# A change to a kernel

A Trainium2 kernel in raw Bass. Each change is traced through the code before it is run; then its result is given, and at the end why.

## The inputs

From the reference program:

~~~python
D_MODEL = 2048
BATCH = 1
SEQ = 128
DEPTH = 1
DEC_BATCH = 1
DEC_SEQ = 128
PAST_LEN = 128
GRID_W = 64
NORM_EPS = 1e-6
M_HEADS = 4
M_QK = 128
M_V = 256
M_CHUNK = 64
M_QK_W = M_HEADS * M_QK
M_V_W = M_HEADS * M_V
M_GATES = 4 * M_HEADS
A_HEADS = 16
A_KV = 4
A_GROUP = A_HEADS // A_KV
A_HD = 64
A_Q_W = A_HEADS * A_HD
A_KV_W = A_KV * A_HD
WINDOW = 128
ROPE_THETA = 10000.0
D_FF = 5632
N_MOD = 9
IN_SIZES = (M_QK_W, M_QK_W, M_V_W, M_V_W, M_GATES, A_Q_W, A_KV_W, A_KV_W, D_MODEL, D_MODEL)
IN_COLS = 2 * M_QK_W + 2 * M_V_W + M_GATES + A_Q_W + 2 * A_KV_W + 2 * D_MODEL
kernel_name = 'hybrid_mlstm_swa_flow_step'
~~~

The reference program's inputs, by name, type and shape:

~~~text
x_prompt: float32 [1, 128, 2048]
x_sample: float32 [1, 128, 2048]
cache_attn_k: float32 [1, 1, 128, 4, 64]
cache_attn_v: float32 [1, 1, 128, 4, 64]
state_mlstm_C: float32 [1, 1, 2, 4, 256, 128]
state_mlstm_n: float32 [1, 1, 2, 4, 128]
state_mlstm_m: float32 [1, 1, 2, 4]
c: float32 [1, 2048]
c_ctx: float32 [2048]
ada_w: float32 [1, 2048, 18432]
ada_b: float32 [1, 18432]
norm_ffn1_w: float32 [1, 2048]
ffn1_wi: float32 [1, 2048, 11264]
ffn1_wo: float32 [1, 5632, 2048]
norm_mix_w: float32 [1, 2048]
w_in: float32 [1, 2048, 8720]
mlstm_gate_b: float32 [1, 16]
mlstm_norm_w: float32 [1, 1024]
attn_q_norm_w: float32 [1, 64]
attn_k_norm_w: float32 [1, 64]
attn_sink: float32 [1, 16]
w_proj_m: float32 [1, 1024, 2048]
w_proj_a: float32 [1, 1024, 2048]
w_out: float32 [1, 2048, 2048]
norm_ffn2_w: float32 [1, 2048]
ffn2_wi: float32 [1, 2048, 11264]
ffn2_wo: float32 [1, 5632, 2048]
~~~

## The kernel

This version passes the check below. Parts that the changes do not touch are left out, as marked.

~~~python
from contextlib import ExitStack
import numpy as np
import concourse.bass as bass
from concourse import mybir
F32 = mybir.dt.float32
F32R = mybir.dt.float32r
ALU = mybir.AluOpType
ACT = mybir.ActivationFunctionType
AX = mybir.AxisListType
P = 128
D = 2048
KD = D // P
GROUPS = 2
CTX, LAT = 0, 1
TOK = GROUPS * P
CH = 512
NCH = D // CH
D_FF = 5632
FCH = D_FF // CH
MH, MQK, MV = 4, 128, 256
AH, AKV, HD = 16, 4, 64
NMOD = 9
EPS = 1e-6
GRID_W = 64
NEG = -3.0e38
# ... lines 26 to 34 left out
NG = 4 * MH
IN_GM = ZCH * CH + NG
U_F1 = 0
FFN_UNITS = 16 + (FCH - 1) * 24 + 8
U_IN = U_F1 + FFN_UNITS
# ... lines 40 to 46 left out
RAW, SPL = 4, 4
SH1, SC1, G1, SH2, SC2, G2, SH3, SC3, G3 = range(NMOD)
# ... lines 49 to 59 stand in the diff
    c = np.zeros((P, C_W), np.float32)
    s, t = np.arange(P)[:, None], np.arange(P)[None, :]
    c[:, C_ID:C_ID + P] = s == t
# ... lines 63 to 81 left out
        self.eng, self.sem, self.n = eng, sem, 0
    def __call__(self, *instructions):
        for ins in instructions:
# ... lines 85 to 87 left out
def build(nc, I, O):
    ctx = ExitStack()
    with ctx:
        def sem(name):
            return ctx.enter_context(nc.semaphore(name))
        def sems(name, n):
            return [sem(f"{name}{i}") for i in range(n)]
        BASE = (nc.sbuf_base + 63) // 64 * 64
        top = [BASE]
        def place(name, shape, dt=F32, at=None):
            if at is not None:
                top[0] = at
            size = 4 * int(np.prod(shape[1:]))
            t = nc.alloc_sbuf_tensor_at(name, shape, dt, offset=top[0])
            top[0] += (size + 31) // 32 * 32
            assert top[0] <= 229344, (name, top[0])
            return t
# ... lines 105 to 111 left out
        cst = place("cst", [P, C_W])
        adacols = place("adacols", [P, NMOD * KD, GROUPS])
        ctile = place("ctile", [P, KD, 32])
        normw = place("normw", [P, 3, KD])
        acol = place("acol", [P, KD, GROUPS])
# ... lines 117 to 123 stand in the diff
        acc = place("acc", [P, GROUPS, D])
        AFTER_ACC = top[0]
        ada_x = place("ada_x", [P, 2, 4, CH], at=SLOT)
# ... lines 127 to 132 left out
        Z = place("Z", [P, GROUPS, ZW], at=SLOT)
        SCR = top[0]
        ada_w_sb = place("ada_w_sb", [P, 4, 4, CH])
# ... lines 136 to 141 stand in the diff
        ada_bias = place("ada_bias", [P, 2, CH])
# ... lines 143 to 172 left out
        n0_rows = place("n0_rows", [2 * MH, P])
# ... lines 174 to 179 stand in the diff
        CT = place("CT", [P, 2 * MH, MV + 1], at=SCR + 16480)
        c_new = place("c_new", [P, 2, MH * 2, MQK], at=SCR + 16480)
        qkT = place("qkT", [P, 4, MH, P], at=SCR + 16480 + 8256)
# ... lines 183 to 189 left out
        kTz_lat = place("kTz_lat", [P, AKV, 2, 2 * P], at=SCR + 16480)
        qT = place("qT", [P, GROUPS, AH // 2, P], at=SCR + 16480 + 8256 + 2048)
        probT = place("probT", [P, 2, CH])
# ... lines 193 to 198 stand in the diff
        mix = place("mix", [P, GROUPS, D], at=SLOT + 16384)
        n_new = place("n_new", [2, MH * P], at=SCR + 16480 + 8256)
        ps = nc.alloc_psum_tensor("ps", [P, 8, CH], F32)
        gate_dram = nc.dram_tensor("gate_dram", (3, KD, GROUPS, P), F32).ap()
        ident = cst[:, C_ID:C_ID + P]
        raw_landed = sems("raw_landed", RAW)
        hi_ready, lo_ready, units_done = sem("hi_ready"), sem("lo_ready"), sem("units_done")
        cst_landed, rows_landed, x_landed = sem("cst_landed"), sem("rows_landed"), sem("x_landed")
# ... lines 207 to 213 stand in the diff
        gT_ps, gT_ready, ada_blk_ready, ada_T_done = sem("gT_ps"), sem("gT_ready"), sem("ada_blk_ready"), sem("ada_T_done")
        ctile_zeroed = sem("ctile_zeroed")
        bias_zeroed, xm_act, acol_ready = sem("bias_zeroed"), sem("xm_act"), sem("acol_ready")
# ... lines 217 to 219 left out
        norm_ps, xm_ready, xT_hi_ready, xT_lo_ready = sem("norm_ps"), sem("xm_ready"), sem("xT_hi_ready"), sem("xT_lo_ready")
# ... lines 221 to 259 left out
        def landed(c, q):
            if q > 1:
                return 16 * (c + 1)
            return 16 * (c + 1 - min(3, (c - 1) // 2 if c > 1 else 0)) if isinstance(c, int) else 16 * (c - 2)
# ... lines 264 to 269 left out
            def ada_load(n, tiles=range(4)):
                c = PRE_CHUNKS[n]
                if 0 in tiles:
                    at_least(sp, ada_rows_done, n - 1)
                    src = I["ada_b"][0:1, c * CH:(c + 1) * CH].broadcast_to([GROUPS, CH])
                    sp.dma_start(ada_bias[0:GROUPS, n % 2, :], src).then_inc(bias_landed[n % 2], 16)
                for q in tiles:
                    w = I["ada_w"][0].rearrange("(q k p) n -> q p k n", k=4, p=P)[q]
                    if n in (3, 5, 7) and q < 2:
                        at_least(sp, ada_used, 4 * n + q - 7 if n > 3 else 0)
                        sp.dma_start(ada_x[:, q, :, :], w[:, :, c * CH:(c + 1) * CH]).then_inc(ada_x_landed[q], 16)
                    else:
                        at_least(sp, ada_used, 4 * n + q - (7 if n in (4, 6, 8) and q < 2 else 3))
                        sp.dma_start(ada_w_sb[:, q, :, :], w[:, :, c * CH:(c + 1) * CH]).then_inc(ada_landed[q], 16)
# ... lines 284 to 354 left out
        def _(pool):
# ... lines 356 to 373 left out
            for d in range(2):
                pool.dma_start(m0_row[32 * d + MH:32 * d + 2 * MH, :],
                             I["state_mlstm_m"][0, 0, d].rearrange("(h a) -> h a", a=1)).then_inc(misc_landed, 16)
            def gate_load(r):
                for g in range(GROUPS):
                    row = gate_dram[r].rearrange("(a k) g p -> g a k p", a=1)[g]
                    pool.dma_start(gate_bc[:, g, :].rearrange("q (k p) -> q k p", p=P),
                                   row.broadcast_to([P, KD, P])).then_inc(gate_landed, 16)
            def gate_store(r, at):
                pool.dma_start(gate_dram[r].rearrange("k g p -> (k g) p"), gate_rows[:, at, :]).then_inc(gate_stored, 16)
# ... lines 384 to 386 left out
            pool.wait_ge(ada_used, 4 * (ADA_PRE + 2 * (FCH - 1)))
# ... lines 388 to 394 stand in the diff
            pool.dma_start(O["new_mlstm_m"][0, 0:1, 1, :], mt[0:1, 1, 0:MH]).then_inc(state_stored, 16)
# ... lines 396 to 405 left out
            chain = Chain(pool, pool_chain)
# ... lines 407 to 413 left out
            for h0, h1 in ((0, AH), (AH, HN)):
# ... lines 415 to 422 left out
                ins = pool.tensor_tensor(z, z, head_tmp[:, 0:n, :], ALU.add)
                if h0 == 0:
                    chain(ins)
            ins.then_inc(rope_done, 1)
# ... lines 427 to 430 left out
            pool.dma_start(m_normw[:], all_rows(I["mlstm_norm_w"], MH * MV)).then_inc(mnorm_landed, 16)
            pool.wait_ge(mnorm_landed, 16)
            for c in range(2):
                pool.wait_ge(z_copied, ZCH - 1 + c)
                zo = Z[:, :, ZO + c * CH:ZO + (c + 1) * CH]
                ins = pool.tensor_tensor(zo, zo, m_normw[:, c * CH:(c + 1) * CH].unsqueeze(1).to_broadcast([P, GROUPS, CH]), ALU.mult)
# ... lines 437 to 450 stand in the diff
        def _(pe):
            def ada_q(c, q):
# ... lines 453 to 457 left out
                else:
                    pe.wait_ge(ada_landed[q], landed(c, q))
# ... lines 460 to 463 left out
                mm.then_inc(ada_used, 1)
            def ada_acc(c):
                for q in range(4):
                    ada_q(c, q)
            def vec_direct(c):
                pe.wait_ge(ada_rows_done, c)
                pe.wait_ge(ada_landed[0], landed(c, 0))
# ... lines 471 to 487 stand in the diff
                for b in range(4):
                    mm = pe.matmul(ps[32 * b:32 * b + 32, 7, 0:P], cst[:, C_SEL:C_SEL + 32],
                                   ada_rows_sb[:, b * P:(b + 1) * P], start=True, stop=True)
                mm.then_inc(ada_sel_done, 1)
            def ada_T(c):
                pe.wait_ge(ada_blk_ready, c + 1)
                pe.transpose(ps[:, 7, P:2 * P], ada_rows_sb[:, 0:P], ident).then_inc(ada_T_done, 1)
# ... lines 495 to 532 left out
            def x_chunk(us, ux, banks, between=None, stage=None):
                for k in range(8):
                    if stage is not None:
                        pe.wait_ge(xT_lo_ready, 8 * stage + k + 1)
                        if k == 0:
                            pe.wait_ge(xm_act, 8 * stage + 1)
                    unit(us + k, ux, xT_hi, xT_lo, 2 * k, banks, k == 0, k == 7)
                    if between:
                        between(k)
# ... lines 542 to 546 left out
            def ffn(f, u0, stage):
# ... lines 548 to 664 left out
                def step(i, between=None, a=None):
                    ffn_in(i, u0 + 16, (i - 1) * 24, a)
                    ffn_out(i - 1, u0 + 32, (i - 1) * 24, between=between)
                    if a is not None:
                        pe.wait_ge(gate_rows_ready, i - 1)
                        ada_sel(a + 1)
                    h_transposes(i)
                if f == 0:
# ... lines 673 to 690 stand in the diff
                    gate_T((G3,))
                    step(FCH - 1)
                def end_between(n):
                    if n == 0:
# ... lines 695 to 702 stand in the diff
            ada_sel(0)
            ada_T(0)
# ... lines 705 to 710 left out
            pe.wait_ge(ada_cols_done, 2)
            norm0(range(7, 8))
# ... lines 713 to 730 stand in the diff
                    mm = pe.matmul(ps[0:2 * NG, 4, 0:TOK], wg[:, k, :, :].rearrange("p a n -> p (a n)"), xT[:, k, :],
                                   start=(k + half == 0), stop=(k == KD - 1 and half == 1))
# ... lines 733 to 748 left out
            def scan_T():
# ... lines 750 to 752 left out
                pe.transpose(ps[:, 4, 40:40 + 2 * MH], n0_rows[:], cst[0:2 * MH, C_ID:C_ID + 2 * MH]).then_inc(mT_ps, 1)
            def m_last():
                pe.wait_ge(m_ready, 1)
                for d in range(2):
                    last = (P - 1, 0)[d]
# ... lines 758 to 760 left out
            for v in range(16):
# ... lines 762 to 785 stand in the diff
                    m_last()
# ... lines 787 to 921 left out
            def mixed_T(j):
# ... lines 923 to 936 left out
                                          Z[:, g, o:o + P], ident)
# ... lines 938 to 944 stand in the diff
                    pe.wait_ge(z_copied, {8: 5, 16: 6, 32: 7}[b])
# ... lines 946 to 1007 left out
            for j in range(8):
# ... lines 1009 to 1011 left out
                if j == 4:
                    pe.wait_ge(gm_used, NCH)
                if j == 6:
                    pe.wait_ge(mix_ready, NCH)
# ... lines 1016 to 1020 left out
            for n in range(NCH):
                if n >= 2:
                    pe.wait_ge(x_updated, NCH + n - 1)
                for k in range(8 if n < NCH - 1 else 4):
# ... lines 1025 to 1030 stand in the diff
                if g == CTX:
# ... lines 1032 to 1035 left out
        def _(act):
            chain = Chain(act, act_chain)
            def split(us, ux):
                if isinstance(ux, int) and us + ux >= U_END:
                    return
                slot = (us // 2) % RAW
                if us % 2 == 0:
                    act.wait_ge(raw_landed[slot], 16 * (us // 2 // RAW + 1) + ux * 2)
                at_least(act, units_done, us + ux - SPL + 1)
                half = us % 2
                act.copy(w_hi[:, us % SPL, :, :], raw_w[:, slot, 2 * half:2 * half + 2, :]).then_inc(hi_ready, 1)
            def ada_load(c, par, tiles=range(4), macs=None):
                src = I["ada_b"][0:1, bass.ds(c * CH, CH)].broadcast_to([GROUPS, CH])
                if 0 in tiles:
                    at_least(act, ada_rows_done, c - 1)
                    act.dma_start(ada_bias[0:GROUPS, par, :], src).then_inc(bias_landed[par], 16)
                for q in tiles:
                    w = I["ada_w"][0].rearrange("(q k p) n -> q p k n", k=4, p=P)[q]
                    if macs is None:
                        at_least(act, ada_used, 4 * c + q - 3)
# ... lines 1056 to 1061 stand in the diff
                if before:
# ... lines 1063 to 1071 left out
            def norm0_quarter(q):
# ... lines 1073 to 1079 left out
                for b in range(2):
                    for g in range(GROUPS):
                        k = 4 * q + 2 + b
                        ins = act.activation(xm[:, k, g * P:(g + 1) * P], xm[:, k, g * P:(g + 1) * P], ACT.Identity,
                                             scale=acol[:, k, g:g + 1], bias=adacols[:, SH1 * KD + k, g:g + 1])
# ... lines 1085 to 1122 left out
            def ffn(f, u0):
# ... lines 1124 to 1130 left out
                def ffn_in(i, us, ux, ada=None, last=False, g3=None):
                    first = isinstance(i, int) and i == 0
                    for k in range(16):
                        if not isinstance(i, int) or k or i:
                            split(us + k + AHEAD, ux)
# ... lines 1136 to 1143 stand in the diff
                            ada_load(ada + 2, 0, (1,), (i - 2) * VEC1 + 8)
# ... lines 1145 to 1149 left out
                def step(i, ux, last=False, g3=None):
                    ffn_in(i, u0 + 16, ux, 2 * i + ADA_PRE - 2 if f == 0 else None, last, g3)
                    for k in range(8):
                        split(u0 + 32 + k + AHEAD, ux)
                        if f == 0:
                            if k == 0:
                                ada_load(2 * i + ADA_PRE, 0, (0,))
                            if k == 3 and not last:
                                ada_load(2 * i + ADA_PRE, 0, (2,), (i - 2) * VEC1 + 16)
                            if k == 6 and not last:
                                ada_load(2 * i + ADA_PRE, 0, (3,))
# ... lines 1161 to 1219 left out
            act.dma_start(cst[:], I["consts"]).then_inc(cst_landed, 16)
            for n, name in enumerate(("c_ctx", "c", "norm_ffn1_w", "norm_mix_w", "norm_ffn2_w")):
# ... lines 1222 to 1227 stand in the diff
            act.wait_ge(ctile_zeroed, 1)
            act.activation(ctile[:, :, 0:GROUPS].rearrange("p k g -> p g k"),
# ... lines 1230 to 1249 left out
            def evict(n):
                c, banks = Z_ORDER[n], (0, 2, 0, 2, 6, 6, 6, 4, 6)[n]
                act.wait_ge(units_done, U_IN + 8 * n + 8)
# ... lines 1253 to 1260 left out
                act.activation(dst, src, ACT.Sigmoid if c in (4, 5) else ACT.Copy).then_inc(z_copied, 1)
# ... lines 1262 to 1269 stand in the diff
                    act.activation(den[:], exp_negm[:], ACT.Ln, bias=1.0).then_inc(softplus_ready, 1)
                if v == 28:
                    act.wait_ge(mt_ready, 1)
                    act.activation(exp_negm[:], mt[:].rearrange("p d c -> p (d c)"), ACT.Exp, scale=-1.0).then_inc(exps_ready, 1)
# ... lines 1274 to 1279 left out
            def decays_of(i):
# ... lines 1281 to 1283 left out
                for hd in range(MH):
                    ins = act.activation(decays[:, i % 2, hd, :], ps[:, 4 + i % 2, hd * P:(hd + 1) * P], ACT.Exp,
                                         bias=apad[:, d, g * MH + hd:g * MH + hd + 1], scale=-1.0)
# ... lines 1287 to 1293 left out
            def exps(i):
# ... lines 1295 to 1297 left out
                for c in range(heads):
                    col = 4 * i + c if i < 4 else AH + 2 * (i - 4) + c
                    ins = act.activation(prob[:, i % 2, c * keys:(c + 1) * keys], ps[:, i % 2, c * keys:(c + 1) * keys],
                                         ACT.Exp, bias=neg_max[:, col:col + 1], accum_out=row_sum[:, col:col + 1])
                ins.then_inc(prob_ready, 1)
# ... lines 1303 to 1305 left out
            def mixed_hi(j):
# ... lines 1307 to 1314 stand in the diff
                        act.copy(qkT[:, n, :, :].rearrange("p h t -> p (h t)"), ps[:, n, :]).then_inc(qkT_copied_act, 1)
# ... lines 1316 to 1364 left out
            def blocks_hi(hi, src_ps, done):
                for j in range(8):
                    act.wait_ge(src_ps, j + 1)
                    act.copy(hi[:, 2 * j:2 * j + 2, :].rearrange("p a t -> p (a t)"), ps[:, j, :]).then_inc(done, 1)
# ... lines 1369 to 1374 stand in the diff
                        act.activation(sgm[:], ps[:, 0:2, :], ACT.Sigmoid).then_inc(sgm_ready, 1)
# ... lines 1376 to 1382 stand in the diff
                split(U_OUT + k + AHEAD, 0)
                if k % 8 == 4 and k > 8:
                    n = k // 8 - 1
                    act.wait_ge(x_updated, NCH + n + 1)
# ... lines 1387 to 1397 left out
        def _(dve):
            chain = Chain(dve, dve_chain)
            def split(us, ux):
                if isinstance(ux, int) and us + ux >= U_END:
                    return
                slot, half = (us // 2) % RAW, us % 2
# ... lines 1404 to 1406 left out
            def ada_rows(c, par, uses):
                dve.wait_ge(ada_used, 4 * c + 4)
                dve.wait_ge(bias_landed[par], uses)
                at_least(dve, ada_T_done, c)
                dve.tensor_tensor(ada_rows_sb[:], ps[:, 6, :], ada_bias[:, par, :], ALU.add).then_inc(ada_rows_done, 1)
# ... lines 1412 to 1415 left out
            def ada_blk(c):
                dve.wait_ge(ada_sel_done, c + 1)
                dve.tensor_copy(ada_rows_sb[:, 0:P], ps[:, 7, 0:P]).then_inc(ada_blk_ready, 1)
            def ada_cols(c):
                dve.wait_ge(ada_T_done, c + 1)
# ... lines 1421 to 1426 stand in the diff
                    acol[:], adacols[:, sc * KD:(sc + 1) * KD, :], 1.0,
                    normw[:, s, :].unsqueeze(2).to_broadcast([P, KD, GROUPS]), ALU.add, ALU.mult).then_inc(acol_ready, 1)
            def variance(s, g, squares):
                dve.wait_ge(sumsq_ready, 2 * NCH * s + squares)
                chain(dve.tensor_reduce(small[:, 8 + g:9 + g], small[:, 4 * g:4 * g + NCH], AX.X, ALU.add))
                dve.tensor_scalar(small[:, 10 + g:11 + g], small[:, 8 + g:9 + g], 1.0 / D, EPS, ALU.mult, ALU.add).then_inc(var_ready, 1)
# ... lines 1433 to 1494 left out
            def ffn(f, u0):
# ... lines 1496 to 1500 left out
                def hT_lo_last():
                    for a in range(2):
                        dve.wait_ge(hT_hi_ready, (FCH + 1) * f + FCH + a)
# ... lines 1504 to 1523 stand in the diff
                        if k or not first:
# ... lines 1525 to 1527 left out
                        if ada is not None:
                            if k == 0:
                                ada_blk(ada - 1)
                            if k == 4:
                                ada_cols(ada - 1)
                                ada_rows(ada, 0, 8 * ada + 16)
                            if k == 8:
                                ada_blk(ada)
                            products(MACS1, 4, ada + 1, (i - 2) * VEC1, k)
                        if g3:
                            products(MACS2, 0, g3[1], g3[2], g3[0] + k)
                        if k == 15:
                            dve.wait_ge(units_done, us + ux + 16)
                            dve.wait_ge(silu_done, FCH * f + i + 1)
                            if not first:
                                dve.wait_ge(hT_ps, FCH * f + i)
                            dve.tensor_tensor(h[:], sg[:], ps[:, 2:4, :], ALU.mult).then_inc(h_done, 1)
                def ffn_out(j, us, ux, ada=None, g3=None):
                    for k in range(8):
                        split(us + k + AHEAD, ux)
                        if ada is not None:
# ... lines 1549 to 1551 left out
                            if k == 6:
                                ada_rows(ada + 1, 1, 8 * ada + 16)
                            products(MACS1, 4, ada + 1, (j - 1) * VEC1, 16 + k)
# ... lines 1555 to 1566 stand in the diff
                            banks = 4 if n % 2 == 0 else 2
                            dve.wait_ge(units_done, us + ux + k + 1)
                            dve.wait_ge(acc_done, 45 * f + 4 * j + n + 1)
                            dve.tensor_tensor(acc[:, :, c], acc[:, :, c], ps[:, banks:banks + 2, :], ALU.add).then_inc(acc_done, 1)
                def ffn_end(us):
                    done = 45 * f + 4 * (FCH - 1) + 1
# ... lines 1573 to 1583 left out
                    def third(g):
                        c = cols[2]
                        ins = dve.tensor_tensor(acc[:, g, c], acc[:, g, c], ps[:, 4 + g, :], ALU.add)
# ... lines 1587 to 1674 left out
                if f == 0:
                    with dve.Fori(2, FCH) as i:
# ... lines 1677 to 1683 stand in the diff
                    step(FCH - 1)
                ffn_end(u0 + 16 + 24 * (FCH - 1))
            dve.memset(ada_bias[:], 0.0).then_inc(bias_zeroed, 1)
            dve.memset(ctile[:], 0.0).then_inc(ctile_zeroed, 1)
            dve.wait_ge(ctile_zeroed, 1)
            dve.memset(ctile[:, 0, 16:17], 1.0).then_inc(one_ready, 1)
# ... lines 1690 to 1692 left out
            for t in scan:
                ins = dve.memset(t[:], NEG)
# ... lines 1695 to 1701 stand in the diff
            for g in range(GROUPS):
                variance(0, g, 2 * NCH)
# ... lines 1704 to 1734 left out
            def log_forget():
                dve.wait_ge(softplus_ready, 1)
                den_v = den[:].rearrange("p (d g h) -> p d g h", d=2, g=GROUPS)
                for d in range(2):
                    ins = dve.scalar_tensor_tensor(by_dgh(lf[:])[:, d], f_pre[:, d], 0.0, den_v[:, d], ALU.min, ALU.subtract)
                ins.then_inc(lf_ready, 1)
            def gate_sums():
# ... lines 1742 to 1744 left out
                for d in range(2):
                    ins = dve.tensor_tensor(by_dgh(apad[:, :, 0:GROUPS * MH])[:, d], i_pre[:, d], b_v[:, d], ALU.subtract)
# ... lines 1747 to 1755 left out
            def maxima_cols():
# ... lines 1757 to 1759 left out
                dve.tensor_tensor(mt[:], bcol[:], mcol[:], ALU.add).then_inc(mt_ready, 1)
            def key_weights():
                dve.wait_ge(m_last_ps, 1)
# ... lines 1763 to 1771 stand in the diff
                if v == 17:
# ... lines 1773 to 1781 left out
                if v == 27:
# ... lines 1783 to 1794 stand in the diff
                chain(dve.tensor_reduce(stat[:, 0, HN * g + h0:HN * g + h0 + n], head_tmp[:, 0:n, :], AX.X, ALU.add))
# ... lines 1796 to 1871 left out
            for b in range(64):
# ... lines 1873 to 1876 left out
                if b == 46:
# ... lines 1878 to 1884 stand in the diff
                        dve.wait_ge(qkT_ps, n + 1)
# ... lines 1886 to 1970 left out
                if b == 63:
# ... lines 1972 to 1975 left out
                    dve.tensor_tensor(mix[:, :, 0:CH], sgm[:], sga0, ALU.add).then_inc(mix_ready, 1)
            def blocks_lo(lo, hi, hi_done, done):
                for j in range(8):
                    dve.wait_ge(hi_done, j + 1)
                    dve.tensor_tensor(lo[:, 2 * j:2 * j + 2, :].rearrange("p a t -> p (a t)"), ps[:, j, :],
                                      hi[:, 2 * j:2 * j + 2, :].bitcast(F32).rearrange("p a t -> p (a t)"),
                                      ALU.subtract).then_inc(done, 1)
# ... lines 1983 to 1988 stand in the diff
                        dve.tensor_tensor(sgm[:], sgm[:], ps[:, 4:6, :], ALU.mult).then_inc(gm_used, 1)
                    if k == 23:
                        dve.wait_ge(units_done, U_MERGE + 24 + ux)
                        dve.wait_ge(sga_ready, n + 1)
# ... lines 1993 to 2004 stand in the diff
# ... lines 2005 to 2008 left out
                dve.tensor_tensor(x[:, :, c], x[:, :, c], y_tmp[:], ALU.add).then_inc(x_updated, 1)
            dve.wait_ge(ctx_done, 3)
            chain(dve.tensor_tensor(y_tmp[:, CTX, :], ps[:, 2, :], gate_bc[:, CTX, c], ALU.mult))
            dve.tensor_tensor(x[:, CTX, c], x[:, CTX, c], y_tmp[:, CTX, :], ALU.add).then_inc(x_ctx, 1)
# ... lines 2013 to 2028 left out
def kernel(**inputs):
# ... lines 2030 to 2032 left out
    arrays, I, O = {}, {}, {}
# ... lines 2034 to 2036 left out
        I[name] = nc.dram_tensor(f"in_{name}", a.shape, F32, kind="ExternalInput").ap()
    for name, shape in OUTPUTS:
        O[name] = nc.dram_tensor(f"out_{name}", shape, F32, kind="ExternalOutput").ap()
# ... lines 2040 to 2042 left out
~~~

## The check

Each version is built for the chip and then run in the instruction-level simulator with its race detector on. The run must end, and the outputs must be finite and agree with the reference within bounds. A version can fail by a data race, a semaphore race, a deadlock, NaN or inf, wrong values, a read of memory that it has not written, or a refusal by the build. The simulator fills memory that was never written with NaN and refuses most reads of bytes that still belong to an earlier tile.

## Change 1, to the kernel above

~~~diff
--- before.py
+++ after.py
@@ -49,11 +49,22 @@
 ADA_PRE = 8
 PRE_CHUNKS = [v * 4 + q for q in range(4) for v in (SC1, SH1)] + [4 * G1]
 QT = 6
-VEC1, VEC2 = 20, 28
+VCH = 4 * SC3
+VEC1, VEC = 20, 2 * KD
+VEC_Z = (FCH - 2) * VEC1
+VEC_M = VEC_Z + VEC
+VEC_F2 = VEC_M + 3 * VEC
 MACS1 = {8: (0,), 9: (1, 2), 10: (3, 4), 11: (5, 6), 12: (7, 8), 13: (9, 10), 14: (11, 12), 16: (13, 14), 17: (15,), 18: (16, 17), 19: (18,), 20: (19,)}
-MACS2 = {6: (0,), 7: (1,), 8: (2,), 9: (3,), 10: (4,), 11: (5,), 12: (6,), 13: (7,), 14: (8,), 16: (9,), 18: (10,), 20: (11,), 22: (12, 13),
-         25: (14,), 26: (15,), 27: (16,), 28: (17,), 29: (18,), 30: (19,), 31: (20,), 32: (21,), 33: (22,), 34: (23,), 35: (24,),
-         36: (25,), 37: (26,), 38: (27,)}
+def macs_at(*counts):
+    table, n = {}, 0
+    for slot, many in counts:
+        table[slot] = tuple(range(n, n + many))
+        n += many
+    assert n == VEC
+    return table
+MACS_Z = macs_at(*((v, 2 if v % 2 == 0 else 1) for v in range(2, 23)), (23, 0))
+MACS_M = macs_at(*((v, 2 if v in (1, 3, 4, 6, 8, 9, 11, 13, 14, 16) else 1) for v in range(19)), (20, 1), (21, 1), (22, 1))
+MACS2 = macs_at(*((v, 1) for v in range(6, 15)), (16, 1), (18, 1), (20, 1), (22, 2), *((v, 1) for v in range(25, 33)), *((v, 2) for v in range(33, 37)), (37, 1), (38, 1))
 C_ID, C_TRI, C_MASK, C_COS, C_SIN, C_SEL, C_TWO = 0, 128, 384, 640, 704, 768, 800
 C_W = 816
 def shape_constants():
@@ -117,7 +128,7 @@
         small = place("small", [P, 64])
         gates = place("gates", [P, GROUPS, NG])
         ROWS = top[0]
-        colrows = place("colrows", [80, P])
+        colrows = place("colrows", [112, P])
         diag = place("diag", [P, GROUPS, P], at=ROWS)
         gate_rows = place("gate_rows", [2 * KD, 2, P], at=ROWS)
         SLOT = top[0]
@@ -136,6 +147,7 @@
         AFTER_ADA = top[0]
         vec_acc = place("vec_acc", [P, GROUPS, CH], at=SLOT + 32768)
         assert top[0] <= SCR
+        ada_m = [place("ada_m0", [P, 4, CH], at=SLOT + 8192)]
         gate_bc = place("gate_bc", [P, GROUPS, D], at=SCR + 16384)
         y_tmp = place("y_tmp", [P, GROUPS, CH], at=SCR + 32768 + 4096)
         top[0] = AFTER_ADA
@@ -174,6 +186,7 @@
         stat = place("stat", [P, 3, 2 * (AH + AKV)])
         row_sum = place("row_sum", [P, 2 * AH])
         neg_max = place("neg_max", [P, 2 * AH])
+        biascol = place("biascol", [P, 2 * KD])
         hstat = small[:, 16:48].rearrange("p (a c) -> p a c", a=4)
         num = place("num", [P, NC, MV + 1], at=SCR)
         c_raw = place("c_raw", [P, 2 * MH * 2, MQK], at=SCR)
@@ -193,6 +206,8 @@
         assert top[0] <= END
         hcT_hi = place("hcT_hi", [P, KD, TOK], F32R, at=SCR + (W_AT - SCR) % 256)
         hcT_lo = place("hcT_lo", [P, KD, TOK], F32R)
+        ada_m.append(place("ada_m1", [P, 4, CH]))
+        vec_m = [vec_acc, place("vec_m1", [P, GROUPS, CH]), place("vec_m2", [P, GROUPS, CH])]
         sgm = place("sgm", [P, GROUPS, CH], at=SLOT)
         sga = place("sga", [P, GROUPS, CH])
         sga0 = Z[:, LAT, 0:GROUPS * CH].rearrange("p (g c) -> p g c", g=GROUPS)
@@ -207,7 +222,8 @@
         cols_ps, cond_silu, zeroed = sem("cols_ps"), sem("cond_silu"), sem("zeroed")
         ada_landed, bias_landed = sems("ada_landed", 4), sems("bias_landed", 2)
         ada_x_landed = sems("ada_x_landed", 2)
-        one_ready, mac_done = sem("one_ready"), sem("mac_done")
+        one_ready, mac_done, ada_summed = sem("one_ready"), sem("mac_done"), sem("ada_summed")
+        ada_m_landed = sems("ada_m_landed", 2)
         ada_used, ada_rows_done = sem("ada_used"), sem("ada_rows_done")
         ada_sel_done, ada_cols_done = sem("ada_sel_done"), sem("ada_cols_done")
         sumsq_ready, var_ready, root_ready, diag_ready = sem("sumsq_ready"), sem("var_ready"), sem("root_ready"), sem("diag_ready")
@@ -388,7 +404,8 @@
             gate_load(0)
             pool.wait_ge(gate_rows_ready, FCH - 1)
             gate_store(1, 0)
-            pool.wait_ge(ada_used, 4 * 4 * G3)
+            pool.wait_ge(mac_done, VEC_M)
+            pool.wait_ge(ada_used, 4 * VCH)
             pool.dma_start(c_raw[:], I["state_mlstm_C"][0, 0].rearrange("d h (a p) k -> p (d h a) k", p=P)).then_inc(c_landed, 16)
             pool.wait_ge(mt_ready, 1)
             pool.dma_start(O["new_mlstm_m"][0, 0:1, 0, :], mt[P - 1:P, 0, 0:MH]).then_inc(state_stored, 16)
@@ -437,14 +454,13 @@
             ins.then_inc(zo_ready, 1)
             pool.wait_ge(mix_ready, NCH)
             pool.memset(acc[:], 0.0).then_inc(acc_done, 1)
-            pool.memset(ada_bias[:], 0.0).then_inc(bias_zeroed, 1)
             pool.wait_ge(units_done, U_OUT)
             pool.wait_ge(gate_stored, 32)
             gate_load(1)
             pool.wait_ge(gate_rows_ready, FCH)
             gate_store(2, 0)
             pool.wait_ge(gate_stored, 48)
-            pool.wait_ge(ada_used, 4 * NMOD * NCH)
+            pool.wait_ge(mac_done, VEC_F2 + 4 * VEC)
             pool.wait_ge(x_updated, 2 * NCH)
             gate_load(2)
         @blk.tensor
@@ -471,17 +487,24 @@
                 for j in range(4):
                     mm = pe.matmul(ps[32 * j:32 * j + 32, 6, :], ctile[:, j, :], ada_w_sb[:, 0, j, :], start=True, stop=False)
                 mm.then_inc(ada_used, 1)
-            def vec_sum(c, done, first):
-                if first:
-                    pe.wait_ge(ada_rows_done, c)
+            def vec_sum(c, done):
                 pe.wait_ge(ada_landed[3], landed(c, 3))
                 pe.wait_ge(mac_done, done)
                 flat = ctile[:].rearrange("p k c -> p (k c)")
                 for j in range(2):
-                    pe.matmul(ps[32 * j:32 * j + 32, 6, :], flat[:, 16 - j:48 - j], vec_acc[:, j, :], start=first, stop=True)
+                    pe.matmul(ps[32 * j:32 * j + 32, 6, :], flat[:, 16 - j:48 - j], vec_acc[:, j, :], start=False, stop=True)
                 for j in range(2, 4):
-                    mm = pe.matmul(ps[32 * j:32 * j + 32, 6, :], ctile[:, 12 + j, :], ada_w_sb[:, 3, j, :], start=first, stop=True)
-                mm.then_inc(ada_used, 4 if first else 3)
+                    mm = pe.matmul(ps[32 * j:32 * j + 32, 6, :], ctile[:, 12 + j, :], ada_w_sb[:, 3, j, :], start=False, stop=True)
+                mm.then_inc(ada_used, 3)
+            def column_sums(c, accs, done):
+                pe.wait_ge(ada_cols_done, c)
+                pe.wait_ge(mac_done, done)
+                for n, vec in enumerate(accs):
+                    for b in range(4):
+                        for g in range(GROUPS):
+                            at = 8 * n + 2 * b + g
+                            mm = pe.matmul(ps[:, 6, at:at + 1], vec[:, g, b * P:(b + 1) * P], ctile[:, 0, 16:17], start=True, stop=True)
+                mm.then_inc(ada_summed, len(accs))
             def ada_sel(c):
                 pe.wait_ge(ada_rows_done, c + 1)
                 at_least(pe, ada_cols_done, c)
@@ -673,18 +696,13 @@
                     with pe.Fori(2, FCH) as i:
                         def between(n):
                             if n == 2:
-                                vec_sum(2 * i + ADA_PRE - 1, (i - 1) * VEC1, False)
+                                vec_sum(2 * i + ADA_PRE - 1, (i - 1) * VEC1)
                         step(i, between, 2 * i + ADA_PRE - 2)
                 else:
                     with pe.Fori(1, 5) as t:
-                        c = t + 4 * G3 - 1
                         def between(n):
                             if n == 0:
-                                vec_sum(c, t * VEC2 + (FCH - 2) * VEC1, True)
-                            if n == 1:
-                                ada_sel(c)
-                            if n == 2:
-                                ada_T(c)
+                                column_sums(t + 4 * G3 - 1, [vec_acc], t * VEC + VEC_F2)
                         step(2 * t)
                         step(2 * t + 1, between)
                     pe.wait_ge(ada_cols_done, 4 * NMOD)
@@ -695,8 +713,8 @@
                         ada_T(ADA_PRE + 2 * (FCH - 1) - 1)
                 ffn_out(FCH - 1, u0 + 16 + 24 * (FCH - 1), 0, True, end_between if f == 0 else None)
             pe.wait_ge(cst_landed, 16)
-            pe.wait_ge(rows_landed, 80)
-            pe.transpose(ps[:, 0, 0:80], colrows[:, :], cst[0:80, C_ID:C_ID + 80]).then_inc(cols_ps, 1)
+            pe.wait_ge(rows_landed, 96)
+            pe.transpose(ps[:, 0, 0:112], colrows[:, :], cst[0:112, C_ID:C_ID + 112]).then_inc(cols_ps, 1)
             pe.wait_ge(cond_silu, 1)
             pe.wait_ge(one_ready, 1)
             ada_acc(0)
@@ -713,18 +731,7 @@
             ffn(0, U_F1, 0)
             norm(1)
             for m in range(2):
-                def between(k):
-                    a = 4 * SC3 + m
-                    if k == 3:
-                        if m == 0:
-                            pe.wait_ge(xm_ready, 12)
-                            pe.wait_ge(xm_act, 12)
-                        ada_acc(a)
-                    if k == 5:
-                        ada_sel(a)
-                    if k == 6:
-                        ada_T(a)
-                x_chunk(U_IN + 8 * m, 0, 2 * m, between, 1 if m == 0 else None)
+                x_chunk(U_IN + 8 * m, 0, 2 * m, None, 1 if m == 0 else None)
             pe.wait_ge(wg_ready, 1)
             for k in range(KD):
                 for half, xT in enumerate((xT_hi, xT_lo)):
@@ -762,24 +769,19 @@
                 if v % 8 == 0:
                     pe.wait_ge(z_copied, v // 8 + 1)
                 unit(U_IN + 16 + v, 0, xT_hi, xT_lo, 2 * (v % 8), 2 * (v // 8), v % 8 == 0, v % 8 == 7)
-                a = 4 * SC3 + 2 + v // 8
                 if v == 0:
                     gate_values()
                 if v == 1:
-                    pe.wait_ge(ada_cols_done, 4 * SC3 + 2)
+                    pe.wait_ge(ada_cols_done, VCH)
                     gate_T((G2,))
-                if v in (3, 11):
-                    ada_acc(a)
                 if v == 4:
                     gate_sums()
                 if v == 5:
                     pe.wait_ge(gate_rows_ready, FCH - 1)
-                if v in (5, 13):
-                    ada_sel(a)
-                if v in (6, 14):
-                    ada_T(a)
                 if v == 7:
                     gate_rows_T()
+                if v == 8:
+                    column_sums(VCH, [vec_acc], VEC_M)
                 if v == 10:
                     scan_T()
                 if v == 12:
@@ -938,7 +940,7 @@
                 mm.then_inc(hcT_ps, 1)
             qk_T(0)
             qk_T(1)
-            pe.wait_ge(ada_cols_done, 4 * G3)
+            pe.wait_ge(ada_cols_done, VCH + 1)
             for b in range(64):
                 k = b % 8
                 if b in (8, 16, 32):
@@ -1025,6 +1027,8 @@
                     if n == 0:
                         pe.wait_ge(mixT_lo_ready, min(k + 2, 8))
                     unit(U_OUT + 8 * n + k, 0, xT_hi, xT_lo, 2 * k, 2 * (n % 2), k == 0, k == 7)
+                    if n == 1 and k == 1:
+                        column_sums(VCH + 1, vec_m, VEC_F2)
             for g in range(GROUPS):
                 for k in range(4, 8):
                     mm = unit(U_OUT + 24 + k, 0, xT_hi, xT_lo, 2 * k, 2, False, k == 7, groups=(g,))
@@ -1056,6 +1060,11 @@
                     else:
                         act.wait_ge(mac_done, macs)
                     act.dma_start(ada_w_sb[:, q, :, :], w[:, :, bass.ds(c * CH, CH)]).then_inc(ada_landed[q], 16)
+            def ada_vec(c, tiles, landed, quarters, done):
+                act.wait_ge(mac_done, done)
+                for q in quarters:
+                    w = I["ada_w"][0].rearrange("(q k p) n -> q p k n", k=4, p=P)[q]
+                    act.dma_start(tiles[q], w[:, :, bass.ds(c * CH, CH)]).then_inc(landed[q], 16)
             squares = []
             def sumsq(s, n, g):
                 before = [i for i, (t, h) in enumerate(squares) if h == g]
@@ -1136,8 +1145,7 @@
                         if not first and k == (2 if isinstance(i, int) and i == 1 else 0):
                             hT_hi_of(i - 1)
                         if g3 is not None and k == 0:
-                            act.wait_ge(bias_zeroed, 2)
-                            ada_load(g3, 0)
+                            ada_vec(g3, [ada_w_sb[:, q, :, :] for q in range(4)], ada_landed, range(4), (g3 - 4 * G3) * VEC + VEC_F2)
                         if ada is not None and k == 4:
                             ada_load(ada + 1, 1, (1, 2, 0, 3))
                         if ada is not None and k == 13:
@@ -1222,6 +1230,7 @@
                 src = I[name].rearrange("(k p) -> k p", p=P) if len(I[name].shape) == 1 else \
                     I[name].rearrange("a (k p) -> (a k) p", p=P)
                 act.dma_start(colrows[16 * n:16 * n + 16, :], src).then_inc(rows_landed, 16)
+            act.dma_start(colrows[80:112, :], I["ada_b"][0:1, VCH * CH:].rearrange("a (k p) -> (a k) p", p=P)).then_inc(rows_landed, 16)
             act.dma_start(x[:, CTX, :], I["x_prompt"][0]).then_inc(x_landed, 16)
             act.dma_start(x[:, LAT, :], I["x_sample"][0]).then_inc(x_landed, 16)
             act.wait_ge(cols_ps, 1)
@@ -1262,8 +1271,6 @@
             for v in range(32):
                 if v:
                     split(U_IN + v + AHEAD, 0)
-                if v in (4, 12, 20):
-                    ada_load(4 * SC3 + 1 + v // 8, 1 - v // 8 % 2)
                 if v == 18:
                     act.wait_ge(absf_ready, 1)
                     chain(act.activation(exp_negm[:], absf[:], ACT.Exp, scale=-1.0))
@@ -1307,8 +1314,11 @@
                 act.wait_ge(hcT_ps, j + 1)
                 act.copy(hcT_hi[:, 2 * j:2 * j + 2, :].rearrange("p a t -> p (a t)"),
                          ps[:, (0, 1, 2, 3, 2, 3, 0, 1)[j], :]).then_inc(hcT_hi_ready, 1)
+            m_tiles, m_landed = [ada_m[q % 2][:] for q in range(4)], [ada_m_landed[q % 2] for q in range(4)]
             for b in range(64):
                 split(U_B + b + AHEAD, 0)
+                if b in (60, 62):
+                    ada_vec(VCH + 1, m_tiles, m_landed, ((b - 60) // 2,), VEC_M)
                 if b == 0:
                     for n in range(2):
                         act.wait_ge(qkT_ps, n + 1)
@@ -1369,6 +1379,15 @@
             def merge(n, ux):
                 for k in range(24):
                     split(U_MERGE + k + AHEAD, ux)
+                    base = VEC_M + (n - 1) * VEC
+                    if k == 6:
+                        ada_vec(VCH + n, m_tiles, m_landed, (2,), base + 8)
+                    if k == 11:
+                        ada_vec(VCH + n, m_tiles, m_landed, (3,), base + 16)
+                    if k == 16 and n < NCH - 1:
+                        ada_vec(VCH + n + 1, m_tiles, m_landed, (0,), base + 24)
+                    if k == 23 and n < NCH - 1:
+                        ada_vec(VCH + n + 1, m_tiles, m_landed, (1,), base + VEC)
                     if k == 7:
                         act.wait_ge(units_done, U_MERGE + 8 + ux)
                         act.wait_ge(mix_ready, n)
@@ -1376,7 +1395,7 @@
                     if k == 15:
                         act.wait_ge(units_done, U_MERGE + 16 + ux)
                         act.activation(sga[:], ps[:, 2:4, :], ACT.Sigmoid).then_inc(sga_ready, 1)
-            with act.Fori(1, NCH) as n:
+            for n in range(1, NCH):
                 merge(n, n * 24)
             blocks_hi(xT_hi, mixT_ps, mixT_hi_ready)
             for k in range(8 * NCH - 3):
@@ -1421,6 +1440,29 @@
                 at = PRE_CHUNKS[c] if isinstance(c, int) and c < ADA_PRE else c
                 dve.tensor_copy(adacols[:, bass.ds(4 * at, 4), :],
                                 ps[:, 7, P:2 * P].rearrange("p (b x) -> p b x", x=32)[:, :, 0:GROUPS]).then_inc(ada_cols_done, 1)
+            def sum_cols(c, many=1):
+                dve.wait_ge(ada_summed, c + many - VCH)
+                dve.tensor_tensor(adacols[:, bass.ds(4 * c, 4 * many), :],
+                                  ps[:, 6, 0:8 * many].rearrange("p (b g) -> p b g", g=GROUPS),
+                                  biascol[:, bass.ds(4 * c - 4 * VCH, 4 * many)].unsqueeze(2).to_broadcast([P, 4 * many, GROUPS]),
+                                  ALU.add).then_inc(ada_cols_done, many)
+            def products(table, k0, c, base, v, tiles=None, sems=None, counts=None, acc=vec_acc):
+                for n in table.get(v, ()):
+                    k, g = k0 + n // 2, n % 2
+                    q, j = k // 4, k % 4
+                    if g == 0 and (j == 0 or n == 0):
+                        if tiles:
+                            dve.wait_ge(sems[q], counts[q])
+                        else:
+                            dve.wait_ge(ada_landed[q], landed(c, q))
+                    w = tiles[q][:, j, :] if tiles else ada_w_sb[:, q, j, :]
+                    scale = ctile[:, k, g:g + 1]
+                    if n < 2:
+                        ins = dve.tensor_scalar(acc[:, g, :], w, scale, None, ALU.mult)
+                    else:
+                        dve.wait_ge(mac_done, base + n - 1)
+                        ins = dve.scalar_tensor_tensor(acc[:, g, :], w, scale, acc[:, g, :], ALU.mult, ALU.add)
+                    ins.then_inc(mac_done, 1)
             def scale(s, sc):
                 dve.wait_ge(ada_cols_done, 4 * (sc + 1))
                 dve.scalar_tensor_tensor(
@@ -1504,20 +1546,6 @@
                         dve.tensor_tensor(hT_lo[:, 2 * a:2 * a + 2, :].rearrange("p b t -> p (b t)"), ps[:, 4 + a, :],
                                           hT_hi[:, 2 * a:2 * a + 2, :].bitcast(F32).rearrange("p b t -> p (b t)"),
                                           ALU.subtract).then_inc(hT_lo_ready, 1)
-                def products(table, k0, c, base, v):
-                    for n in table.get(v, ()):
-                        k, g = k0 + n // 2, n % 2
-                        q, j = k // 4, k % 4
-                        if g == 0 and (j == 0 or n == 0):
-                            dve.wait_ge(ada_landed[q], landed(c, q))
-                        scale = ctile[:, k, g:g + 1]
-                        if n < 2:
-                            ins = dve.tensor_scalar(vec_acc[:, g, :], ada_w_sb[:, q, j, :], scale, None, ALU.mult)
-                        else:
-                            dve.wait_ge(mac_done, base + n - 1)
-                            ins = dve.scalar_tensor_tensor(vec_acc[:, g, :], ada_w_sb[:, q, j, :], scale, vec_acc[:, g, :],
-                                                           ALU.mult, ALU.add)
-                        ins.then_inc(mac_done, 1)
                 def ffn_in(i, us, ux, ada=None, g3=None):
                     first = isinstance(i, int) and i == 0
                     for k in range(16):
@@ -1555,12 +1583,8 @@
                         if g3:
                             v, c, base = g3
                             products(MACS2, 0, c, base, v + 16 + k)
-                            if v and k == 2:
-                                ada_rows(c, 0, (c - 15) * 16)
                             if v and k == 4:
-                                ada_blk(c)
-                            if v and k == 6:
-                                ada_cols(c)
+                                sum_cols(c)
                         if k % 2:
                             n = k // 2
                             c = slice(n * CH, (n + 1) * CH)
@@ -1677,7 +1701,7 @@
                         step(i, 2 * i + ADA_PRE - 2)
                 else:
                     with dve.Fori(1, 5) as t:
-                        c, base = t + 4 * G3 - 1, (t - 1) * VEC2 + (FCH - 2) * VEC1
+                        c, base = t + 4 * G3 - 1, (t - 1) * VEC + VEC_F2
                         step(2 * t, g3=(0, c, base))
                         step(2 * t + 1, g3=(24, c, base))
                     gates_copy((G3,), FCH)
@@ -1695,7 +1719,8 @@
             ins.then_inc(zeroed, 1)
             dve.wait_ge(cols_ps, 1)
             dve.wait_ge(cond_silu, 1)
-            chain(dve.tensor_copy(normw[:].rearrange("p s k -> p (s k)"), ps[:, 0, 32:80]))
+            chain(dve.tensor_copy(normw[:].rearrange("p s k -> p (s k)"), ps[:, 0, 32:80]),
+                  dve.tensor_copy(biascol[:], ps[:, 0, 80:112]))
             ada_rows(0, 0, 16)
             ada_blk(0)
             ada_cols(0)
@@ -1763,9 +1788,11 @@
                 for d in range(2):
                     dve.tensor_tensor(wk[:, :, d], apad[:, d, 0:MH], ps[:, 5, 4 * d:4 * d + 4], ALU.subtract).then_inc(wk_arg, 1)
             for v in range(32):
-                a = 4 * SC3 + v // 8
                 if v:
                     split(U_IN + v + AHEAD, 0)
+                products(MACS_Z, 0, VCH, VEC_Z, v)
+                if v == 26:
+                    sum_cols(VCH)
                 if v == 16:
                     dve.wait_ge(gT_ps, 1)
                     dve.tensor_copy(gT[:], ps[0:2 * NG, 4, 0:TOK]).then_inc(gT_ready, 1)
@@ -1783,12 +1810,6 @@
                     maxima_cols()
                 if v == 29:
                     key_weights()
-                if v % 8 == 4:
-                    ada_rows(a, a % 2, 16 * (a // 2 + 1))
-                if v % 8 == 6:
-                    ada_blk(a)
-                if v % 8 == 7:
-                    ada_cols(a)
             def head_squares(g, h0, n):
                 z = Zqk[:, g, h0 * HD:(h0 + n) * HD].rearrange("p (h d) -> p h d", d=HD)
                 chain(dve.tensor_tensor(head_tmp[:, 0:n, :], z, z, ALU.mult))
@@ -1878,7 +1899,6 @@
                     normalised(CTX)
                 split(U_B + b + AHEAD, 0)
                 if b == 0:
-                    dve.wait_ge(ada_used, 4 * 4 * G3)
                     dve.tensor_copy(CT[:, :, MV:MV + 1].rearrange("p n a -> p (n a)"), ps[:, 4, 40:40 + 2 * MH]).then_inc(CT_copied, 1)
                 if b == 1:
                     for n in range(2, 4):
@@ -1983,6 +2003,9 @@
             def merge(n, ux):
                 for k in range(24):
                     split(U_MERGE + k + AHEAD, ux)
+                    products(MACS_M, 0, VCH + n, VEC_M + (n - 1) * VEC, k, [ada_m[0], ada_m[1], ada_m[0], ada_m[1]],
+                             [ada_m_landed[0], ada_m_landed[1], ada_m_landed[0], ada_m_landed[1]],
+                             [32 * n - 16, 32 * n - 16, 32 * n, 32 * n], vec_m[n - 1])
                     if k == 19:
                         dve.wait_ge(units_done, U_MERGE + 20 + ux)
                         dve.wait_ge(sgm_ready, n + 1)
@@ -1993,12 +2016,14 @@
                         dve.tensor_tensor(sga[:], sga[:], ps[:, 6:8, :], ALU.mult).then_inc(ga_used, 1)
                         dve.wait_ge(ga_used, n + 1)
                         dve.tensor_tensor(mix[:, :, bass.ds(n * CH, CH)], sgm[:], sga[:], ALU.add).then_inc(mix_ready, 1)
-            with dve.Fori(1, NCH) as n:
+            for n in range(1, NCH):
                 merge(n, n * 24)
             blocks_lo(xT_lo, xT_hi, mixT_hi_ready, mixT_lo_ready)
             for n in range(NCH):
                 for k in range(8 if n < NCH - 1 else 5):
                     split(U_OUT + 8 * n + k + AHEAD, 0)
+                    if n == 1 and k == 4:
+                        sum_cols(VCH + 1, 3)
                 c = slice(n * CH, (n + 1) * CH)
                 if n == NCH - 1:
                     scale(2, SC3)
~~~

### Trace

1. Hunks in order.
- Constants: VCH = 28, VEC = 32, VEC_Z = 9·20 = 180, VEC_M = 212, VEC_F2 = 212 + 96 = 308, and tables MACS_Z, MACS_M, MACS2.
- Memory: colrows grows to 112 partitions. New tiles are ada_m0 at SLOT+8192, ada_m1, vec_m1, vec_m2 and biascol. New semaphores are ada_summed and ada_m_landed[2].
- Pool: the waits for the c_raw load and for gate_load(2) change, and the ada_bias memset goes.
- PE: vec_sum loses `first`. column_sums writes bank 6, columns 0..23 at most. ada_acc/sel/T go for chunks 28..31 and vec_sum/ada_sel/ada_T go for 32..35. The colrows transpose is wider.
- ACT: ada_vec is new. G3 loads use ada_w_sb and ada_landed, and chunks 29..31 use ada_m and ada_m_landed. The `ada_load` calls at v = 4, 12, 20 go. The merge loop is unrolled.
- DVE: products moves out and takes tiles. sum_cols is new. ada_rows/blk/cols go for chunks 28..35. The merge loop is unrolled.

2. Table totals. MACS_Z has 11 even slots of 2 and 10 odd slots of 1, so 32. MACS_M has 19 slots plus 10 extras plus 3, so 32. MACS2 has 9+3+2+8+8+2 = 32. All three satisfy `assert n == VEC`.

3. Columns. Five transfers of 16 rows plus the 32-row one give rows_landed = 96, which the PE waits for. The transpose writes ps[:, 0, 0:112], and biascol copies 80:112, the 32 bias columns of chunks 28..35. Each new name is written before sum_cols reads it.

4. Phase Z. Does PE at v = 8 wait for products that DVE cannot reach? PE waits mac_done ≥ 212 after unit U_IN+24, so units_done is U_IN+25. DVE's last product is at v = 22, whose split is for U_IN+22+AHEAD and needs units_done U_IN+19+AHEAD. AHEAD is not printed; any value up to 6 is enough, and a ring of four splits implies a small one. No cycle shows here. Next, bank 6: PE waits `ada_cols_done, VCH + 1` before the b loop, so sum_cols(28) at v = 26 has read it.

5. Phase Z memory. vec_acc (4096 bytes at SLOT+32768) lies over part of Z. If Z is nine chunks wide, that is LAT columns 3584..4607. Whether an evict writes them before the PE reads vec_acc depends on Z_ORDER, which is left out. An evict with n ≥ 3 waits for units_done U_IN+32, after the column sums in PE order. Not decided by printed lines for n ≤ 2.

6. Merge loads for n = 1, with base = 212. ada_m0 receives q = 0 at b = 60 (count 16) and q = 2 at k = 6 (count 32); DVE waits 32n-16 = 16 and 32n = 32. Product totals are 8 after v = 4, 16 after v = 9, 24 after v = 14, and 32 after v = 22. ACT waits base+8 at k = 6, base+16 at k = 11, base+24 at k = 16 and base+32 at k = 23. Each buffer's readers are complete before its reload. For n = 3, q = 0 waits 80: loads on ada_m_landed[0] are two per chunk, so the fifth load gives 80. q = 2 gives 96. These counts agree.

7. Do ada_m0 and its neighbours overlap? sgm and sga end at SLOT+8192, ada_m0 ends at SLOT+16384, mix runs to SLOT+32768, and vec_acc follows. Those are disjoint. ada_m0 does cover Z CTX columns 2048..4095. ACT issues it at b = 60 behind its own stream, and the last readers of those columns are in left-out lines; undecided.

8. Output phase. column_sums(29, vec_m, 308) runs at n = 1, k = 1 on bank 6. At n = 0 the PE waited mixT_lo_ready up to 8, so blocks_hi and blocks_lo have finished with bank 6. It raises ada_summed by 3 to 4; sum_cols(29, 3) waits 29+3-28 = 4 and raises ada_cols_done to 32, the value `scale(2, SC3)` needs. Closed by those numbers.

9. FFN 2, first trip, t = 1. DVE has c = 1+32-1 = 32 and base = 308. The first entry is slot 6, n = 0, k = 0, q = 0, j = 0, with tiles None, so `dve.wait_ge(ada_landed[q], landed(c, q))` runs. What does landed give? c is a loop register, not an int, so for q = 0 it is 16·(c-2) = 480. For q = 2 it is 16·(c+1) = 528.

10. What does ada_landed[0] reach? In the passing version every chunk 0..32 adds 16, except the three (n = 3, 5, 7) sent to ada_x_landed: 33-3 = 30 loads, 480, exactly the wait. The change deletes `ada_load(4 * SC3 + 1 + v // 8, ...)`, the loads of chunks 29, 30 and 31 on ada_landed. Their replacements pass `m_landed`, which is ada_m_landed. So after chunk 28 the count is 16·26 = 416, and the load for chunk 32 brings 432. The wait for 480 is 48 short.

11. Can a later load supply the missing 48? The next G3 load, chunk 33, runs `act.wait_ge(mac_done, done)` with done = (33-32)·32+308 = 340. mac_done stands at 308, and only the blocked DVE products raise it. DVE cannot pass, so mac_done cannot rise. For q = 2 the count would likewise be 16·30 = 480 against 528. The diff does not touch `landed`, and its whole body is printed.

12. Is a value missed for chunk 28? landed(28, 0) is an int case: 16·(29-3) = 416, which matches 26 loads. Phase Z therefore proceeds, and the mismatch begins only after the three skipped chunks.

13. Remaining places. If the wait were met, PE's between(0) would wait 308+32t, reached at slot 38, before sum_cols at ffn_out k = 4. The missing ada_bias memset has no printed later reader, since ada_rows is gone for these chunks. gate_load(2) waits mac_done 436 = 308+128, also never reached after the block.

14. Weighing. The landed count is wrong by 48 on every schedule and closes a cycle: DVE waits for ada_landed[0] ≥ 480, and ACT's next load waits for DVE products. The two undecided overlaps in steps 5 and 7 would be met earlier if real, but no printed line shows them. The forecast is a hang in the first G3 trip of the second FFN.

Verdict before the run: it deadlocks (chance of passing: 3 in 100).

### Result

The version deadlocked.

~~~text
DeadlockException: Deadlock detected!
simulate(): machine quiescent with 31 timeline(s) still parked — deadlock:
  core 0 I-10892: parked on SemWait { wait: SyncWait { sync_type: semaphore, id: 113, ant_name: Some("ada_landed0"), wait_mode: sem_ge_reg, wait_value: None, wait_reg: Some("DVE_tmp_10889") }, receive_overhead_ns: 7 }
  core 0 I-11480: parked on SemWait { wait: SyncWait { sync_type: semaphore, id: 105, ant_name: Some("lo_ready"), wait_mode: sem_ge_reg, wait_value: None, wait_reg: Some("SP_tmp_832") }, receive_overhead_ns: 0 }
  core 0 I-5915: parked on SemWait { wait: SyncWait { sync_type: semaphore, id: 105, ant_name: Some("lo_ready"), wait_mode: sem_ge_reg, wait_value: None, wait_reg: Some("PE_tmp_5912") }, receive_overhead_ns: 29 }
  core 0 I-8651: parked on SemWait { wait: SyncWait { sync
~~~

## Trying a fix

Steps 9 to 11 found this fault: DVE's I-10892, parked on ada_landed0 through a register, is their wait for 480 where 432 can arrive. Chunks 29 to 31 left ada_landed, so both MACS2 calls must pass an index three lower, leaving FFN 1's counts alone.

~~~diff
--- before.py
+++ after.py
@@ -1564,5 +1564,5 @@
                             products(MACS1, 4, ada + 1, (i - 2) * VEC1, k)
                         if g3:
-                            products(MACS2, 0, g3[1], g3[2], g3[0] + k)
+                            products(MACS2, 0, g3[1] - 3, g3[2], g3[0] + k)
                         if k == 15:
                             dve.wait_ge(units_done, us + ux + 16)
@@ -1583,5 +1583,5 @@
                         if g3:
                             v, c, base = g3
-                            products(MACS2, 0, c, base, v + 16 + k)
+                            products(MACS2, 0, c - 3, base, v + 16 + k)
                             if v and k == 4:
                                 sum_cols(c)
~~~

For chunk 32 the waits become 432 for q below 2 and 480 above, exactly the loads issued; each later trip adds 16. Without tiles, products uses c only in landed, so column indices stay right, and mac_done can reach 436. No memory or semaphore is added. The main risk is a hidden fault: biascol must survive until the last sum_cols, and its neighbours and other overlaps rest on left-out lines. A pass is likely. Chance of passing: 76 in 100.

The patched version failed with a semaphore race.

~~~text
SemaphoreRace: The program ends on core 0 but no engine of the core is ordered after these semaphore increments. Wait for each on core 0 before the program ends (a plain Pool drain also waits for Pool's own DMAs):
  semaphore $117 bias_landed0: Activation (I-7486) (incremented it to 240)
~~~

### A second try, on top of the first

The first fault is gone: the message no longer names ada_landed0, and the program now runs to its end. Another fault, which the deadlock hid, shows. Activation's I-7486 raised bias_landed0 to 240 and no engine is ordered after it. 240 is 15 loads of 16: the even chunks 0 to 28. The fifteenth is chunk 28's, likely from `ada_load(2 * i + ADA_PRE, 0, (0,))` at i = 10. Its waiter was ada_rows(28, 0, 16 * 15) at v = 4, which the change deleted. Chunks 29 to 35 no longer load a bias, and chunk 27's is awaited in FFN 1. A repair must supply that wait. Dropping the load would rest on a left-out call, so DVE waits at v = 4, before mac_done reaches VEC_M.

~~~diff
--- before.py
+++ after.py
@@ -1791,4 +1791,6 @@
                 if v:
                     split(U_IN + v + AHEAD, 0)
+                if v == 4:
+                    dve.wait_ge(bias_landed[0], 16 * (VCH // 2 + 1))
                 products(MACS_Z, 0, VCH, VEC_Z, v)
                 if v == 26:
~~~

The wait asks for 16 * 15 = 240, the value in the message, at the place where the passing version waited for it. The load is issued in FFN 1 and needs nothing from this loop, so no cycle arises. DVE's later increments carry the order to Pool through mac_done 212. The message names no other semaphore. Wrong values from an overwritten biascol remain the main risk, though the program's end makes a pass likely. Chance of passing: 85 in 100.

The patched version passed the check.

The pass confirms both repairs together: 432 and 480 end the deadlock, and the wait for 240 orders DVE after chunk 28's bias load. It was not run on a chip. The patch cures both faults but keeps a transfer with no printed reader, now that `biascol` supplies that bias. "A repair must supply that wait" is too strict: leaving out that bias load, while keeping chunk 28's weights, would also remove the unawaited increment. Which call issued I-7486, and which call passes `last`, rest on left-out lines; the count of 240 does not.

## Why change 1 failed

The rule: a wait for at least a count can end only if that many increments can arrive without the waiter's own later work, and to cover a load by a wait on that load's own semaphore the count must take in that load's increments. Before the change, the `ada_load` calls at v = 4, 12, 20 helped to bring the count that `landed` computes from the chunk number. A chip would stop too, since the Trainium skill ("Debugging Trainium Hangs") names unsatisfiable semaphore waits as a cause of hangs; not run.

The second fault has its own rule, which the check's message states: some engine must be ordered after each such increment before the program ends. Where a removed consumer held the only wait that covered its load, that load must go with it or be awaited by another wait or, for one of Pool's own DMAs, by a plain Pool drain.

The trace in hindsight. Steps 9 to 11 decided the first fault, and they hold. The trace missed the second: step 1 lists the removal of ada_rows for chunks 28 to 35, and step 13 looks at the `ada_bias` memset, but neither asks who still waits for the bias load of chunk 28.

Step 4 rests on the unprinted AHEAD and on DVE's split wait, which is also left out. Steps 5 and 7 rest on left-out lines (`Z_ORDER`, the last readers of Z). The patched version keeps those buffers and passes, so the checker does not object to either overlap; the chip is not settled by that.

To carry over. When some loads of a stream move to another semaphore, recount every later threshold on the old semaphore; here that means `landed`, separately for the int and the loop-register branch and for each q. When a consumer is deleted, look also for the load that only its wait covered.
